# A change to a kernel

A Trainium2 kernel in raw Bass. Each change is traced through the code before it is run; then its result is given, and at the end why.

## The inputs

From the reference program:

~~~python
D_MODEL = 1024
BATCH = 1
SEQ = 512
DEPTH = 2
DEC_BATCH = 8
DEC_SEQ = 16
PAST_LEN = 512
CHUNK = 64
N_AB = (DEPTH + 1) // 2
N_ATT = DEPTH // 2
D_A = D_MODEL // 2
HEAD_A = 64
H_A = D_A // HEAD_A
DECAY_LORA = 64
AAA_LORA = 64
GATE_LORA = 128
A_COLS = 3 * D_A + DECAY_LORA + AAA_LORA + GATE_LORA
LNX_EPS = 64e-5
D_B = D_MODEL - D_A
GROUP_CH = 16
N_GROUPS = D_B // GROUP_CH
P_STATE = 64
AB_COLS = A_COLS + D_B
HEAD_DIM = 64
N_HEADS = D_MODEL // HEAD_DIM
N_KV = 4
GQ = N_HEADS // N_KV
WINDOW = 128
WIN_CHUNKS = WINDOW // CHUNK
WIN_BUF = min(WINDOW, PAST_LEN)
QKV_COLS = (N_HEADS + 2 * N_KV) * HEAD_DIM
SCALE = HEAD_DIM ** -0.5
D_FF = 4 * D_MODEL
RMS_EPS = 1e-6
kernel_name = 'hybrid_rwkv7_s5_swa_stream_step'
~~~

The reference program's inputs, by name, type and shape:

~~~text
x_prompt: float32 [1, 512, 1024]
x_sample: float32 [8, 16, 1024]
state_rwkv: float32 [1, 8, 8, 64, 64]
state_shift: float32 [1, 8, 1792]
state_ssm_re: float32 [1, 8, 32, 64]
state_ssm_im: float32 [1, 8, 32, 64]
cache_k: float32 [1, 8, 128, 4, 64]
cache_v: float32 [1, 8, 128, 4, 64]
norm_mix: float32 [2, 1024]
norm_ffn: float32 [2, 1024]
ab_w_in: float32 [1, 1024, 2304]
ab_mu: float32 [1, 1792]
rwkv_w0: float32 [1, 512]
rwkv_w2: float32 [1, 64, 512]
rwkv_a0: float32 [1, 512]
rwkv_a2: float32 [1, 64, 512]
rwkv_g2: float32 [1, 128, 512]
rwkv_k_k: float32 [1, 512]
rwkv_k_a: float32 [1, 512]
rwkv_r_k: float32 [1, 8, 64]
rwkv_lnx_w: float32 [1, 512]
rwkv_lnx_b: float32 [1, 512]
s5_lam_re: float32 [1, 32, 64]
s5_lam_im: float32 [1, 32, 64]
s5_log_dt: float32 [1, 32]
s5_b_re: float32 [1, 32, 64, 16]
s5_b_im: float32 [1, 32, 64, 16]
s5_c_re: float32 [1, 32, 16, 64]
s5_c_im: float32 [1, 32, 16, 64]
s5_d: float32 [1, 512]
s5_w_glu: float32 [1, 512, 512]
ab_w_out: float32 [1, 1024, 1024]
att_w_qkv: float32 [1, 1024, 1536]
att_q_norm: float32 [1, 64]
att_k_norm: float32 [1, 64]
att_sinks: float32 [1, 16]
att_w_out: float32 [1, 1024, 1024]
ffn_w1: float32 [2, 1024, 4096]
ffn_w2: float32 [2, 4096, 1024]
~~~

## The kernel

This version passes the check below. Parts that the changes do not touch are left out, as marked.

~~~python
from contextlib import ExitStack
import concourse.bass as bass
from concourse import mybir
F32 = mybir.dt.float32
F32R = mybir.dt.float32r
ALU = mybir.AluOpType
ACT = mybir.ActivationFunctionType
AX = mybir.AxisListType
P = 128
D = 1024
KT = D // P
NP_TOK, NB, ST = 512, 8, 16
T = NP_TOK + NB * ST
HALF = T // 2
NPAIR = 4
A_TILES = 14
ZW = 1 + NP_TOK + NB * (1 + ST)
CH = 64
NCH = NP_TOK // CH
L5 = 8
NC5 = T // L5
NCP = NP_TOK // L5
NPR5 = 16
SLOT = 2048
FF_TILES = 16
# ... lines 26 to 32 stand in the diff
N_IN, N_OUT, N_FF, N_QKV = 9, 4, 8, 6
SLOTS = N_IN + N_OUT + 4 * N_FF + N_QKV + N_OUT + 4 * N_FF
AB_ORDER = [4, 5, 6, 7, 0, 1, 2, 3]
QKV_TILES = [8, 9, 10, 11, 0, 1, 2, 3, 4, 5, 6, 7]
NORM_TILES = [t for t in QKV_TILES if t < 10]
UNITS, KV_UNITS, N_EARLY = 20, 5, 15
GAPS = (18, 36, 57, 75, 96)
IN_TILES = [12, 13, 14, 15, 16, 17, 0, 1, 4, 5, 8, 9, 2, 3, 6, 7, 10, 11]
PRM = {}
_at = 0
for _name, _n in (("mu", 14), ("w0", 4), ("a0", 4), ("k_k", 4), ("k_a", 4), ("r_k", 4), ("lnw", 4), ("lnb", 4),
                  ("g", 32), ("qn", 1), ("kn", 1), ("eps", 1), ("eps_q", 1), ("eps_ln", 1), ("halfpi", 1), ("d5", 4), ("lre", 16),
                  ("lim", 16), ("ldt", 16), ("sinkp", 16), ("sinks", 8), ("qrow", 64)):
    PRM[_name] = (_at, _n)
    _at += _n
PRM_COLS = _at
# ... lines 49 to 53 left out
C_RST = C_M16 + 16
CST_COLS = C_RST + T
def hybrid_step(nc, xT, w, prm, cst, shift, w2a2, g2, wglu, bc5, h05, s0, ckT, cv, cko, cvo,
                y, o_shift, o_srw, o_prw, o_s5p, o_s5s, o_kv, o_ck, o_cv):
    with ExitStack() as ctx:
        def sb(name, shape, dt=F32, c=ctx):
            return c.enter_context(nc.sbuf_tensor(name, shape, dt))
        PS = ctx.enter_context(nc.psum_tensor("PS", [P, 8, 512], F32))
        X = sb("X", [P, KT, T])
        WR = sb("WR", [P, 2, SLOT])
        PR = sb("PR", [P, PRM_COLS])
        CS = sb("CS", [P, CST_COLS])
# ... lines 66 to 75 left out
        WH = sb("WH", [P, 2, SLOT], F32R)
        WL = sb("WL", [P, 2, SLOT], F32R)
        with ExitStack() as c1:
            HH = sb("HH", [P, FF_TILES, T], F32R, c1)
            HL = sb("HL", [P, FF_TILES, T], F32R, c1)
            XH = sb("XH", [P, KT, T], F32R, c1)
            XL = sb("XL", [P, KT, T], F32R, c1)
        XHB, XLB = HH[:, 0:KT], HH[:, KT:2 * KT]
        with ExitStack() as c3:
# ... lines 85 to 98 left out
            with ExitStack() as c4:
# ... lines 100 to 104 left out
                BC = sb("BC", [P, 4, NPR5, 16], F32, c4)
# ... lines 106 to 109 left out
                HB = sb("HB", [P, 2, 3, NPR5, NB], F32, c4)
# ... lines 111 to 121 left out
            WG = WR[:, 0].rearrange("p (k c) -> p k c", k=4)
# ... lines 123 to 140 left out
        XF = X[:, :, :].rearrange("p k t -> p (k t)")
# ... lines 142 to 155 left out
        SPL = CS[:, C_PS * P:C_PS * P + 256]
# ... lines 157 to 172 left out
        def prm_col(name, i=0):
            return PR[:, PRM[name][0] + i:PRM[name][0] + i + 1]
        def prm_cols(name):
            return PR[:, PRM[name][0]:PRM[name][0] + PRM[name][1]]
        def cstt(i):
            return CS[:, i * P:(i + 1) * P]
        IDN, ONES, BD = cstt(C_ID), cstt(C_ONE), cstt(C_BD)
        I64 = CS[:, C_I64:C_I64 + 64]
        RST = XF[:, 2560:2560 + T]
        RSTD = CS[:, C_RST:C_RST + T]
        ROWM = CS[:, C_ROW:C_ROW + 4]
        MASK16 = CS[:, C_M16:C_M16 + 16]
        def half_mask(at):
            return CS[:, at:at + 64]
        def prompt_cols(ap2d):
            return ap2d[:, 0:NP_TOK].rearrange("p (c t) -> p t c", t=L5)
        def sample_cols(ap2d, h):
            return ap2d[:, NP_TOK:T].rearrange("p (b h t) -> p h t b", h=2, t=L5)[:, h]
# ... lines 191 to 196 stand in the diff
        wh_in = [sem("wh_in0"), sem("wh_in1")]
        unit_done = sem("unit_done")
        unit_evac = sem("unit_evac")
        sq_added = sem("sq_added")
        sq_ready, norm_sum, rms_ready = sem("sq_ready"), sem("norm_sum"), sem("rms_ready")
        xn_hi, xn_lo = sem("xn_hi"), sem("xn_lo")
        h_hi, h_lo = sem("h_hi"), sem("h_lo")
        dve_seq, act_seq = sem("dve_seq"), sem("act_seq")
        u_relayout = [sem(f"u_relayout{a}") for a in range(4)]
        ud_out = [sem(f"ud_out{a}") for a in range(4)]
        glu_w_in, s5_in = sem("glu_w_in"), sem("s5_in")
        yd_out, y_relayout = sem("yd_out"), [sem(f"y_relayout{a}") for a in range(4)]
        s5_arg, s5_fn = sem("s5_arg"), sem("s5_fn")
# ... lines 210 to 256 left out
        stages, at = {}, 0
        for name, n in (("in", N_IN), ("out", N_OUT), ("up00", N_FF), ("dn00", N_FF), ("up01", N_FF), ("dn01", N_FF),
                        ("qkv", N_QKV), ("ao", N_OUT), ("up10", N_FF), ("dn10", N_FF), ("up11", N_FF), ("dn11", N_FF)):
            stages[name] = (at, n)
            at += n
        assert at == SLOTS
# ... lines 263 to 273 left out
        TOK_ORDER, TOK_BANK = [4, 0, 1, 2, 3], [4, 5, 4, 5, 4]
# ... lines 275 to 289 left out
        def group_banks(g, at):
            n = len(GROUPS[g])
            return PS[:, BANK[g]:BANK[g] + 2, at:at + 64 * n].rearrange("p c (i k) -> p i c k", k=64)
        def wa_bank(p, low):
            return 4 if p == 0 else 6
        def kk_bank(p):
            return 5 if p == 0 else 7
        def kk_back_bank(p):
            return 4 if p == 0 else 6
        def bonus_bank(p):
            return 2 if p == 0 else 6
        def ln_bank(p):
            return 4 if p == NPAIR - 1 else 6
        def active(l):
            return [g for g in range(3) if LEVELS[g] > l]
        def lvn(p, l, g):
# ... lines 306 to 318 stand in the diff
                    sp.dma_start(WR[:, r], w[bass.ds(2 * i + r, 1)].rearrange("a p c -> p (a c)")).then_inc(w_in[r], 16)
            def load_in(n):
                sp.wait_ge(w_split, 2 * n - 2)
                sp.dma_start(WR[:, n % 2], w[n]).then_inc(w_in[n % 2], 16)
            def toeplitz(j5):
                sp.wait_ge(gs5_evac, j5 + 1)
                sp.dma_start(GD[j5], GS5).then_inc(gd_out, 16)
                sp.wait_ge(gd_out, 16 * (j5 + 1))
                if j5 > 0:
                    sp.wait_ge(y5_done, j5)
                rows = GD[j5].rearrange("(g c) x -> c g x", c=16)
                for n in range(L5):
                    sp.dma_start(TOE[16 * (7 - n):16 * (8 - n), :, 16 * n:P], rows[:, :, 0:P - 16 * n]).then_inc(toe_in, 16)
            load_in(2)
# ... lines 333 to 343 left out
            sp.wait_ge(w_split, 2 * N_IN)
            sp.dma_start(WG, wglu).then_inc(glu_w_in, 16)
            for a in range(4):
                sp.wait_ge(g_out, a + 1)
                sp.dma_start(YD[a], UC[:, a].rearrange("p g c -> p (g c)")).then_inc(yd_out, 16)
                sp.wait_ge(yd_out, 16 * (a + 1))
            for a in range(4):
                rows = YD[a].rearrange("(t c) (g n) -> g c t n", c=16, g=8)
                for g in range(8):
                    sp.dma_start(UF[16 * g:16 * g + 16, a], rows[g]).then_inc(y_relayout[a], 16)
            for k in range(KT):
                if k != 4:
                    sp.dma_start(X[:, k], xT[:, k]).then_inc(x_in[k], 16)
            sp.wait_ge(glu_done, 4)
            sp.wait_ge(cs_ready, NPAIR)
            sp.dma_start(X[:, 4], xT[:, 4]).then_inc(x_in[4], 16)
            sp.dma_start(WR[:, 0], w[N_IN + 1]).then_inc(w_in[0], 16)
            sp.wait_ge(w_split, 2 * N_IN + 2)
            sp.dma_start(WR[:, 1], w[N_IN + 2]).then_inc(w_in[1], 16)
            with sp.Fori((N_IN + 3) // 2, SLOTS // 2) as i:
                load(i)
            if SLOTS % 2:
                sp.wait_ge(w_split, 2 * (SLOTS - 2))
                sp.dma_start(WR[:, 0], w[SLOTS - 1]).then_inc(w_in[0], 16)
        @block.gpsimd
        def _(pool):
            def wslot(i):
                return w[i] if isinstance(i, int) else w[bass.ds(i, 1)].rearrange("a p c -> p (a c)")
            def split(r, k, reused):
                if reused:
                    pool.wait_ge(unit_done, 4 * k + (2 * r - 2))
                pool.dma_start(WH[:, r], wslot(2 * k + r)).then_inc(wh_in[r], 16)
                pool.wait_ge(w_in[r], 16 * k + 16)
                pool.wait_ge(wh_in[r], 16 * k + 16)
                nc.gpsimd.tensor_tensor(WL[:, r], WR[:, r], WH[:, r].bitcast(F32), ALU.subtract).then_inc(w_split, 2)
            o = sequencer(pool, pool_seq)
            gt, M, A, S_ = nc.gpsimd.tensor_tensor, ALU.mult, ALU.add, ALU.subtract
            def mix(tile, dst):
                zp = Z[:, tile, 1 + NP_TOK:ZW].rearrange("p (b t) -> p b t", b=NB)
                ds_ = dst[:, NP_TOK:T].rearrange("p (b t) -> p b t", b=NB)
                gt(dst[:, 0:NP_TOK], Z[:, tile, 0:NP_TOK], Z[:, tile, 1:1 + NP_TOK], S_)
                o(gt(ds_, zp[:, :, 0:ST], zp[:, :, 1:1 + ST], S_))
# ... lines 386 to 395 left out
                return gt(TM3[:, a].rearrange("p b (h k) -> p b h k", h=2), src.unsqueeze(1).broadcast_to(four),
                          ROWM.unsqueeze(2).unsqueeze(3).broadcast_to(four), M).then_inc(um_ready, 1)
            def rwkv():
                pool.wait_ge(mixed, 3)
                mix(0, RKV[:, 0]).then_inc(r_mixed, 1)
                pool.wait_ge(unit_done, 2 * N_IN)
                nc.gpsimd.memset(SG[:, 0], 0.0).then_inc(rwkv_zeros, 1)
                beta_kappa(0)
                for p in range(NPAIR):
                    pool.wait_ge(tr_done, 5 * p + 5)
                    pool.wait_ge(tok_ready, 5 * p + 1)
                    masked(0, TOK[:, 4, 0].rearrange("p (h k) -> p h k", h=2))
                    masked(2, TOK[:, 4, 2].rearrange("p (h k) -> p h k", h=2))
                    pool.wait_ge(au_ready, 3 * p + 1)
# ... lines 410 to 416 stand in the diff
                for r in range(2):
                    split(r, i, True)
            split(0, N_IN // 2, True)
            rwkv()
            pool.wait_ge(gh_done, 2 * NPAIR)
            pool.wait_ge(ro_done, NPAIR)
            split(1, N_IN // 2, True)
            with pool.Fori(N_IN // 2 + 1, SLOTS // 2) as i:
                for r in range(2):
                    split(r, i, True)
            if SLOTS % 2:
                split(0, SLOTS // 2, True)
        @block.tensor
        def _(pe):
# ... lines 431 to 437 stand in the diff
                last.then_inc(norm_sum, 1)
            def xn_wait(n):
                def wait(k):
                    pe.wait_ge(xn_hi, n * KT + k + 1)
                    pe.wait_ge(xn_lo, n * KT + k + 1)
# ... lines 443 to 455 stand in the diff
                            cols = slice(h * HALF, (h + 1) * HALF)
# ... lines 457 to 463 stand in the diff
                        norm(L)
            def slot(name, i, u, xh, xl, kt, first=None, between=None):
                s0 = stages[name][0]
                par = (s0 + u) % 2
                pe.wait_ge(w_split, 2 * i + 2 * (s0 + 1))
                wh = WH[:, par].rearrange("p (k c) -> p k c", k=kt)
                wl = WL[:, par].rearrange("p (k c) -> p k c", k=kt)
                for j in range(2):
                    bank = first[j] if first else 2 * j
                    if name == "in" and i == 2:
                        pe.wait_ge(unit_evac, j + 1)
                    elif bank < 4:
                        pe.wait_ge(unit_evac, 2 * i + (2 * s0 + j - 1))
                    if bank == 4:
                        pe.wait_ge(rms_ready, 1)
                    for h in (range(2) if kt == KT else [j]):
                        out = PS[:, bank + (h if kt == KT else 0), 0:HALF]
                        cols = slice(h * HALF, (h + 1) * HALF)
                        wc = slice(j * P, (j + 1) * P) if kt == KT else slice(0, P)
                        for k in range(kt):
                            mm(out, wh[:, k, wc], xh[:, k, cols], start=(k == 0), stop=False)
                            mm(out, wh[:, k, wc], xl[:, k, cols], start=False, stop=False)
                            last = mm(out, wl[:, k, wc], xh[:, k, cols], start=False, stop=(k == kt - 1))
                            if h == 1 and k == kt - 1 and between:
                                last.then_inc(unit_done, 1)
                            if between:
                                between(48 * j + 24 * h + 3 * k + 3)
                    if not between:
                        last.then_inc(unit_done, 1)
            def stage(name, xh, xl, kt, wait=None, order=None, L=None):
                if wait:
                    slot_as_ready(name, xh, xl, kt, wait, order or range(kt), L)
                    slot(name, 1, 1, xh, xl, kt)
                with pe.Fori(1 if wait else 0, stages[name][1] // 2) as i:
                    for u in range(2):
# ... lines 499 to 504 stand in the diff
                for ri in range(2):
                    for j in range(4):
                        last = tr(PS[:, 4 + ri, j * P:(j + 1) * P], M1T[:, ri, j], IDN)
                    last.then_inc(m1_transposed, 1)
            def s5_ends(j5):
                pe.wait_ge(u_relayout[j5], 16 * L5)
                pe.wait_ge(m1_ready, 2 * j5 + 2)
                for ri in range(2):
                    for j in range(4):
                        for g in range(2):
                            q = slice(64 * g, 64 * g + 64)
                            last = mm(PS[q, 4 + ri, j * NC5:(j + 1) * NC5], M1[:, ri, j, q], UC[:, j5, 4 * g + j],
                                      start=True, stop=True)
# ... lines 518 to 541 left out
            def glu(j):
# ... lines 543 to 545 left out
                for k in range(4):
                    if j == 0:
                        pe.wait_ge(y_relayout[k], 16 * 8)
                    for h in range(2):
                        last = mm(PS[:, 6 + h, 0:HALF], WG[:, k, j * P:(j + 1) * P],
# ... lines 551 to 553 left out
            def halves(bank, a, x):
                for h in range(2):
                    last = mm(PS[:, bank + h, 0:HALF], a, x[:, h * HALF:(h + 1) * HALF], start=True, stop=True)
# ... lines 557 to 559 left out
                    pe.wait_ge(lora_act, 2)
                    pe.wait_ge(lora_w_in, 16)
                    pe.wait_ge(gs5_evac, 4)
                    pe.wait_ge(xs_evac, 8)
                if p == 0 and low == 1:
                    pe.wait_ge(wa_act, 1)
                if p > 0 and low == 0:
                    pe.wait_ge(u0_ready, p)
                if p > 0 and low == 1:
                    pe.wait_ge(wa_act, 2 * p + 1)
                if p > 1 and low == 1:
                    pe.wait_ge(oc_ready, p - 1)
                r = slice(64 * low, 64 * low + 64)
                halves(wa_bank(p, low), W2[r, p * P:(p + 1) * P], TL[r, 0]).then_inc(wa_done, 1)
# ... lines 574 to 580 stand in the diff
            def beside(i):
                def part(n):
                    at = (2 * i + (n - 1) // 48, (n - 1) % 48 + 1)
                    if at in S5_AT:
                        step, *what = S5_AT[at]
                        step(*what)
                return part
            def kk(p):
                pe.wait_ge(kk_sq, p + 1)
                pe.wait_ge(wa_act, 2 * p + 2)
                for t in range(5):
                    last = mm(PS[:, kk_bank(p), 2 * t:2 * t + 2], TP[:, 4, t * P:(t + 1) * P], BD[:, 0:P:64],
                              start=True, stop=True)
                last.then_inc(kk_sum, 1)
# ... lines 595 to 648 left out
            def outputs(p):
# ... lines 650 to 655 left out
                for s in range(NB):
                    a = NP_TOK + s * ST
                    for hh in range(2):
                        last = mm(PS[half(hh), 7, a - HALF:a - HALF + ST], S0[half(hh), s], RT(p)[half(hh), a:a + ST],
                                  start=True, stop=True)
                last.then_inc(oo_done, 1)
            def by_token(p, i):
                t = TOK_ORDER[i]
                cols, b = slice(t * P, (t + 1) * P), TOK_BANK[i]
                if i >= 2:
                    pe.wait_ge(tok_ready, 5 * p + i - 1)
                tr(PS[:, b, 0:P], BETA[:, cols], IDN)
                tr(PS[:, b, P:2 * P], KAPPA(p)[:, cols], IDN)
                tr(PS[:, b, 2 * P:3 * P], RKV[:, 2, cols], IDN)
                tr(PS[:, b, 3 * P:4 * P], ARS[p % 2][:, t, 0], IDN).then_inc(tr_done, 1)
            def gram(p, g):
                n = len(GROUPS[g])
                for i, t in enumerate(GROUPS[g]):
                    for a, x in enumerate((BETA, KAPPA(p))):
                        for c, hh in QUADS:
                            at, tok = 256 * i + P * a, slice(t * P + 64 * c, t * P + 64 * c + 64)
                            last = mm(PS[half(c), BANK[g] + hh, at:at + P], x[half(hh), tok], ARS[p % 2][half(hh), t, :, half(c)],
                                      start=True, stop=True)
                last.then_inc(gram_done, 1)
            def first_level(p, g):
                pe.wait_ge(gm_ready, 3 * p + g + 1)
                for i, t in enumerate(GROUPS[g]):
# ... lines 683 to 687 left out
            def values_in(p):
# ... lines 689 to 693 left out
                for t in range(5):
                    for hh in range(2):
                        at, gm = P * (t % 4) + 64 * hh, gm_at(t, hh, 2)
                        for c in range(2):
                            last = mm(PS[half(c), 6 + t // 4, at:at + 64], GM[half(c), gm:gm + 64], TOK[half(c), t, 2, half(hh)],
                                      start=True, stop=True)
                last.then_inc(u0_done, 1)
            def level_x(p, l):
                for g in active(l):
                    pe.wait_ge(*((tt_first, 3 * p + g + 1) if l == 0 else (tt_ready, lvn(p, l - 1, g) + 1)))
                    for i, t in enumerate(GROUPS[g]):
                        for hh in range(2):
                            at, gm, t0 = P * i + 64 * hh, gm_at(t, hh, 0), tt_at(t, 0, hh)
                            for c in range(2):
                                last = mm(PS[half(c), BANK[g], at:at + 64], GM[half(c), gm:gm + 64], TT[half(c), t0:t0 + 64],
                                          start=True, stop=True)
                    last.then_inc(lx_done, 1)
            def level_t(p, l):
                for g in active(l):
                    pe.wait_ge(xm_ready, lvn(p, l, g) + 1)
                    for i, t in enumerate(GROUPS[g]):
                        for hh in range(2):
                            xm, t1 = xm_at(t, hh), tt_at(t, 1, hh)
                            if l + 1 < LEVELS[g]:
                                at = 256 * i + 64 * hh
                                for c in range(2):
                                    mm(PS[half(c), BANK[g] + 1, at:at + 64], TT[half(c), t1:t1 + 64], XM[half(c), xm:xm + 64],
                                       start=True, stop=True)
                            at = 256 * i + P + 64 * hh
                            for c in range(2):
                                last = mm(PS[half(c), BANK[g] + 1, at:at + 64], XM[half(c), xm:xm + 64], TT[half(c), t1:t1 + 64],
                                          start=True, stop=True)
                    last.then_inc(lt_done, 1)
            def tile_au(p, g):
                pe.wait_ge(tt_ready, lvn(p, LEVELS[g] - 1, g) + 1)
                pe.wait_ge(u0_ready, p + 1)
                for i, t in enumerate(GROUPS[g]):
                    for hh in range(2):
                        at, t1 = 256 * i + P * hh, tt_at(t, 1, hh)
                        for c in range(2):
                            last = mm(PS[half(c), BANK[g], at:at + P], TT[half(c), t1:t1 + 64], TOK[half(c), t, 3:5, half(hh)],
                                      start=True, stop=True)
                last.then_inc(au_done, 1)
            def reads(p, g):
                for i, t in enumerate(GROUPS[g]):
# ... lines 739 to 742 left out
            def tile_gh(p, g):
                pe.wait_ge(au_ready, 3 * p + g + 2)
                reads(p, g)
                for i, t in enumerate(GROUPS[g]):
                    at, ah = 256 + 64 * i, 384 + 64 * i
                    for c, hh in QUADS:
                        mm(PS[half(hh), BANK[g] + c, at:at + 64], AU[half(c), t, hh, 0], TOK[half(c), t, 0, half(hh)],
# ... lines 750 to 898 left out
            def query_sums(p):
                pe.wait_ge(qk_sq, 2 * p + 4)
                for m in range(2):
                    for t in range(5):
                        at = 10 * m + 2 * t
                        last = mm(PS[:, 2, at:at + 2], SC[:, m, t * P:(t + 1) * P], BD[:, 0:P:64], start=True, stop=True)
# ... lines 905 to 992 left out
            def ao_part(j, ks):
                s0 = stages["ao"][0]
                wh = WH[:, s0 % 2].rearrange("p (k c) -> p k c", k=KT)
                wl = WL[:, s0 % 2].rearrange("p (k c) -> p k c", k=KT)
                wc = slice(j * P, (j + 1) * P)
                for k in ks:
                    pe.wait_ge(o_lo, KV_UNITS * (k // 2 + 1))
                    for h in range(2):
                        out, cols = PS[:, 2 * j + h, 0:HALF], slice(h * HALF, (h + 1) * HALF)
                        mm(out, wh[:, k, wc], XHB[:, k, cols], start=(k == 0), stop=False)
                        mm(out, wh[:, k, wc], XLB[:, k, cols], start=False, stop=False)
                        last = mm(out, wl[:, k, wc], XHB[:, k, cols], start=False, stop=(k == KT - 1))
                    if k == KT - 1:
                        last.then_inc(unit_done, 1)
            def qkv_attention():
# ... lines 1008 to 1013 left out
                pe.wait_ge(w_split, 2 * AO + 2)
# ... lines 1015 to 1043 left out
            def mlp(l, n):
                stage(f"up{l}0", XH, XL, KT, xn_wait(n), L=n - 1)
# ... lines 1046 to 1067 left out
        def _(act):
            o = sequencer(act, act_seq)
            fn = nc.scalar.activation
            def halves(bank):
                return PS[:, bank:bank + 2, 0:HALF]
            def h2(ap):
                return ap.rearrange("p (h t) -> p h t", h=2)
            def norm(L, n):
                xh = XHB if L == 0 else XH
                for k in range(KT):
                    if L == 0:
                        if k == 0:
                            act.wait_ge(params_in, 16)
                            fn(S5[:, 0], prm_cols("ldt"), ACT.Exp).then_inc(s5_fn, 1)
                        act.wait_ge(x_in[k], 16)
                    else:
                        act.wait_ge(unit_evac, NORM_UNIT[L](k))
                    fn(xh[:, k], X[:, k], ACT.Copy, scale=prm_col("g", 8 * L + k)).then_inc(xn_hi, 1)
# ... lines 1086 to 1095 stand in the diff
                act.wait_ge(unit_evac, a + 3)
                act.dma_start(UD[a], UF[:, a].rearrange("p t n -> p (t n)")).then_inc(ud_out[a], 16)
            def u_in(a):
                if a == 0:
                    act.wait_ge(xn_lo, KT)
                    act.wait_ge(sq_ready, KT)
                act.wait_ge(ud_out[a], 16)
                rows = UD[a].rearrange("(g c) (t n) -> t c g n", c=16, t=L5)
                for t in range(L5):
                    act.dma_start(UC[16 * (7 - t):16 * (8 - t), a], rows[t]).then_inc(u_relayout[a], 16)
            def s5_scalars():
                act.wait_ge(s5_arg, 1)
                fn(S5[:, 4], S5[:, 2], ACT.Exp)
                fn(S5[:, 10], S5[:, 2], ACT.Exp, scale=float(L5))
                fn(S5[:, 8], S5[:, 6], ACT.Sin)
                fn(S5[:, 9], S5[:, 7], ACT.Sin, bias=prm_col("halfpi"), scale=-1.0).then_inc(s5_fn, 1)
# ... lines 1112 to 1154 left out
            def in_stage():
# ... lines 1156 to 1182 left out
                act.dma_start(RST, cst[:, C_RST:CST_COLS]).then_inc(rst_in, 16)
                act.wait_ge(hs_ready, 4)
                act.dma_start(o_s5p, HE[:, :, :]).then_inc(stored, 16)
                act.dma_start(o_s5s, HB[:, :, 2]).then_inc(stored, 16)
# ... lines 1187 to 1222 left out
            def tile_au(p, at, g):
                t0, n = GROUPS[g][0], len(GROUPS[g])
                act.wait_ge(au_done, 3 * p + at + 1)
                fn(AU[:, t0:t0 + n].rearrange("p i h a k -> p (i h a k)"), PS[:, BANK[g], 0:256 * n],
                   ACT.Copy).then_inc(au_ready, 1)
            def tile_o0(p):
                act.wait_ge(ro_done, p + 1)
                fn(O0.rearrange("p (i c k) -> p i c k", c=2, k=64), PS[:, 6:8, 0:HALF].rearrange("p c (i k) -> p i c k", k=64),
# ... lines 1231 to 1240 left out
            def tiles(p):
# ... lines 1242 to 1245 left out
                for i, t in enumerate(TOK_ORDER):
# ... lines 1247 to 1253 left out
                act.dma_start(S0[:, :, :], s0[p]).then_inc(s0_in, 16)
# ... lines 1255 to 1356 left out
            def qkv_attention():
# ... lines 1358 to 1383 left out
                    if q >= 1:
                        exps(q - 1)
                    if n == 2 and p < 3:
                        square(4 + 2 * p)
                    if q == 6:
                        cached_keys(2)
                    if q == 15:
                        act.wait_ge(unit_done, end_unit("qkv"))
                        cached_keys(3)
                out_high(17)
                transposed(18)
                out_high(18)
                transposed(19)
                out_high(19)
# ... lines 1398 to 1405 stand in the diff
            in_stage()
            rwkv()
            norm(1, 2)
            hidden("up00", 0)
            hidden("up01", 1)
            norm(2, 3)
            qkv_attention()
            norm(3, 4)
            act.wait_ge(stored, 16 * 7)
            hidden("up10", 2)
            hidden("up11", 3)
            for k in range(KT):
                act.wait_ge(unit_evac, unit0("dn11") + 2 * k + 2)
                act.dma_start(y[:, k], X[:, k]).then_inc(stored, 16)
            act.wait_ge(stored, 16 * (KT + 2 + 2 + 2 + 1))
        @block.vector
        def _(dve):
# ... lines 1423 to 1425 left out
            M, A, S_ = ALU.mult, ALU.add, ALU.subtract
            def h2(ap):
                return ap.rearrange("p (h t) -> p h t", h=2)
            def halves(bank):
                return PS[:, bank:bank + 2, 0:HALF]
            def norm_low(L, n, k):
                xh, xl = (XHB, XLB) if L == 0 else (XH, XL)
                if L == 0:
                    dve.wait_ge(x_in[k], 16)
                dve.wait_ge(xn_hi, n * KT + k + 1)
                stt(xl[:, k], X[:, k], prm_col("g", 8 * L + k), xh[:, k].bitcast(F32), M, S_).then_inc(xn_lo, 1)
                add_square(L, k)
            def rstd(L):
                dve.wait_ge(rms_ready, L + 1)
                o(v.reciprocal(RSTD, RSTD))
            def evac_in(u):
                dve.wait_ge(unit_done, u + 1)
                tile, bank = IN_TILES[u], {2: 6, 3: 4}.get(u, 2 * (u % 2))
                ps, c0 = [PS[:, bank, 0:HALF], PS[:, bank + 1, 0:HALF]], NP_TOK - HALF
                if tile < A_TILES:
                    tt(Z[:, tile, 1:1 + HALF], ps[0], RSTD[:, 0:HALF], M)
                    tt(Z[:, tile, 1 + HALF:1 + NP_TOK], ps[1][:, 0:c0], RSTD[:, HALF:NP_TOK], M)
                    zs = Z[:, tile, 1 + NP_TOK:ZW].rearrange("p (b t) -> p b t", b=NB)
                    last = tt(zs[:, :, 1:1 + ST], ps[1][:, c0:HALF].rearrange("p (b t) -> p b t", b=NB),
                              RSTD[:, NP_TOK:T].rearrange("p (b t) -> p b t", b=NB), M)
                else:
                    uf, c5 = UF[:, tile - A_TILES], HALF // L5
                    tt(uf[:, :, 0:c5], ps[0].rearrange("p (c t) -> p t c", t=L5),
                       RSTD[:, 0:HALF].rearrange("p (c t) -> p t c", t=L5), M)
                    tt(uf[:, :, c5:NCP], ps[1][:, 0:c0].rearrange("p (c t) -> p t c", t=L5),
                       RSTD[:, HALF:NP_TOK].rearrange("p (c t) -> p t c", t=L5), M)
                    us, rs = [x.rearrange("p (b h t) -> p h t b", h=2, t=L5) for x in (ps[1][:, c0:HALF], RSTD[:, NP_TOK:T])]
                    for h in range(2):
                        last = tt(uf[:, :, NCP + h * NB:NCP + (h + 1) * NB], us[:, h], rs[:, h], M)
                last.then_inc(unit_evac, 1)
            def add_square(L, k):
                dve.wait_ge(sq_ready, L * KT + k + 1)
                if k == 1:
                    tt(SC[:, 3], SC[:, 0], SC[:, 1], A).then_inc(sq_added, 1)
                if k > 1:
                    dve.wait_ge(sq_added, (KT - 1) * L + k - 1)
                    tt(SC[:, 3], SC[:, 3], SC[:, k % 2], A).then_inc(sq_added, 1)
            def cmul(outs, a, b, tmp):
# ... lines 1469 to 1472 left out
                for r_out, i_out, pick in outs:
                    tt(r_out, pick(tmp[0]), pick(tmp[1]), S_)
# ... lines 1475 to 1489 left out
            def s5_scalars():
                s = [S5[:, i] for i in range(16)]
                dve.wait_ge(s5_fn, 1)
                o(ts(s[1], prm_cols("lre"), -1e-4, None, ALU.min))
                o(tt(s[2], s[1], s[0], M))
                o(tt(s[3], prm_cols("lim"), s[0], M))
                o(ts(s[5], s[3], 1.0 / 6.283185307179586, ROUND, M, A))
                o(ts(s[5], s[5], -ROUND, None, A))
                o(stt(s[6], s[5], -TWO_PI_HI, s[3], M, A))
                o(stt(s[6], s[5], -TWO_PI_LO, s[6], M, A))
                o(ts(s[6], s[6], 3.1415925, -3.1415925, ALU.min, ALU.max))
                stt(s[7], s[6], -1.0, s[6], M, ALU.max).then_inc(s5_arg, 1)
                yield
                dve.wait_ge(s5_fn, 2)
                v.memset(PW[:, 0, :, 0:1], 1.0)
                o(v.memset(PW[:, 1, :, 0:1], 0.0))
                o(tt(PW[:, 0, :, 1], s[4], s[9], M))
                o(tt(PW[:, 1, :, 1], s[4], s[8], M))
                yield
                for k in (1, 2, 4):
                    a = [PW[:, ri, :, 1:k + 1] for ri in range(2)]
                    b = [PW[:, ri, :, k:k + 1].broadcast_to((P, NPR5, k)) for ri in range(2)]
                    cmul([(PW[:, 0, :, k + 1:2 * k + 1], PW[:, 1, :, k + 1:2 * k + 1], ident)], a, b, tmps((NPR5, k)))
                    yield
            def s5_inputs():
# ... lines 1515 to 1526 left out
                o(tt(s[14], s[14], s[15], S_))
# ... lines 1528 to 1530 left out
                dve.wait_ge(s5_in, 32)
                coef = [s[13].unsqueeze(2).broadcast_to((P, NPR5, 16)), s[14].unsqueeze(2).broadcast_to((P, NPR5, 16))]
                cmul([(BB[:, 0], BB[:, 1], ident)], coef, [BC[:, 0], BC[:, 1]], tmps((NPR5, 16)))
# ... lines 1534 to 1550 left out
            def s5_powers(j5):
# ... lines 1552 to 1563 left out
                tt(m1t[0], t[0], t[1], S_)
                tt(m1t[1], t[2], t[3], A).then_inc(m1t_ready, 1)
                dve.wait_ge(m1t_ready, j5 + 1)
            def s5_outs(j5):
# ... lines 1568 to 1570 left out
                b = [BC[:, 2 + ri, pr].unsqueeze(2).broadcast_to(shape) for ri in range(2)]
# ... lines 1572 to 1579 left out
                tt(CL(j5)[:, 0].rearrange("p j t c -> p (j t c)"), TM[:, 0, 0:n], TM[:, 1, 0:n], S_)
                stt(CL(j5)[:, 1].rearrange("p j t c -> p (j t c)"), TM[:, 2, 0:n], -1.0, TM[:, 3, 0:n], M, S_).then_inc(cl_ready, 1)
# ... lines 1582 to 1588 left out
            def s5_samples(j5):
# ... lines 1590 to 1593 left out
                v.tensor_copy(HS[:, :, :, NCP:NCP + NB], HB[:, :, 0, pr])
                for h in range(2):
                    tt(a, HB[:, :, h, pr], p8[0], M)
                    o(tt(b, HB[:, :, h, pr], p8[1], M))
                    tt(a[:, 0], a[:, 0], b[:, 1], S_)
# ... lines 1599 to 1602 left out
                    o(tt(HB[:, :, h + 1, pr], a, xs, A))
            def s5_states(j5):
# ... lines 1605 to 1613 left out
                o(tt(a[:, 1], a[:, 1], b[:, 0], S_))
# ... lines 1615 to 1622 left out
                for ri, op in ((0, S_), (1, A)):
# ... lines 1624 to 1627 left out
            def mix(tile, dst):
                zp = Z[:, tile, 1 + NP_TOK:ZW].rearrange("p (b t) -> p b t", b=NB)
                ds_ = dst[:, NP_TOK:T].rearrange("p (b t) -> p b t", b=NB)
                tt(dst[:, 0:NP_TOK], Z[:, tile, 0:NP_TOK], Z[:, tile, 1:1 + NP_TOK], S_)
                o(tt(ds_, zp[:, :, 0:ST], zp[:, :, 1:1 + ST], S_))
# ... lines 1633 to 1656 left out
            def decay_sums(p):
# ... lines 1658 to 1665 left out
                tt(T1, T2, T1, S_).then_inc(cs_ready, 1)
# ... lines 1667 to 1722 left out
                dve.wait_ge(ln_sum, 3 * p + 3)
                tt(Z[:, p, 0:T].rearrange("p (h t) -> p h t", h=2), halves(ln_bank(p)), h2(LC(p)), M).then_inc(ab_out, 1)
            def in_stage(steps):
                tables, inputs, turns = steps, s5_inputs(), s5_turns()
                dve.wait_ge(xn_lo, KT)
                v.memset(TOE[:, :, :], 0.0)
                o(v.memset(BBP[:, :, :, :], 0.0))
                next(tables)
                rstd(0)
                next(tables)
                next(tables)
                evac_in(0)
                next(turns)
                next(tables)
# ... lines 1737 to 1748 stand in the diff
                evac_in(6)
                next(turns)
                next(turns)
                evac_in(7)
                s5_powers(1)
                s5_kernel(0)
                next(turns)
                dve.wait_ge(ud_out[1], 16)
                o(v.memset(HS[:, :, :, 0:1], 0.0))
                o(v.memset(RHO[:, :, 0:1], 0.0))
                evac_in(8)
                s5_states(0)
                s5_outs(1)
                s5_powers(2)
                evac_in(9)
# ... lines 1764 to 1766 left out
                evac_in(10)
                s5_states(1)
                evac_in(11)
                s5_powers(3)
                evac_in(12)
# ... lines 1772 to 1774 left out
                evac_in(13)
                s5_states(2)
                evac_in(14)
# ... lines 1778 to 1781 left out
                evac_in(15)
# ... lines 1783 to 1788 left out
                evac_in(16)
                rates(0)
                bonus_terms(0)
                evac_in(17)
# ... lines 1793 to 1859 left out
            def sample_gs(p, a):
# ... lines 1861 to 1863 left out
                at = (256, 0)[a]
                ps = PS[:, 4:6, at:at + 256].rearrange("p c (b k) -> p c b k", b=4)
# ... lines 1866 to 1964 left out
            def ab_low(k):
                dve.wait_ge(xn_hi, KT + AB_ORDER.index(k) + 1)
                if k < 4:
                    tt(XLB[:, k], Z[:, k, 0:T], XHB[:, k].bitcast(F32), S_).then_inc(xn_lo, 1)
                else:
                    hi = XHB[:, k].bitcast(F32)
                    stt(prompt_cols(XLB[:, k]), GO5[k - 4][:, :, 0:NCP], 0.25, prompt_cols(hi), M, S_)
                    for h in range(2):
                        last = stt(sample_cols(XLB[:, k], h), GO5[k - 4][:, :, NCP + h * NB:NCP + (h + 1) * NB], 0.25,
                                   sample_cols(hi, h), M, S_)
                    last.then_inc(xn_lo, 1)
            def add_tiles(name, L):
                dve.wait_ge(unit_evac, unit0(name))
                for k in range(KT):
                    u = unit0(name) + k
                    dve.wait_ge(unit_done, u + 1)
                    xk = h2(X[:, k])
                    if name == "out" or k == 0:
                        dve.wait_ge(x_in[k], 32)
                    else:
                        dve.wait_ge(x_in[k], 48)
                    tt(xk, halves(2 * (k % 2)), xk, A).then_inc(unit_evac, 1)
                    norm_low(L, NORM_AT[L], k)
            def add_halves_norm(name, L):
                u0 = unit0(name)
                dve.wait_ge(unit_evac, u0)
                for k in range(KT):
                    for j in range(2):
                        dve.wait_ge(unit_done, u0 + 2 * k + j + 1)
                        xk = X[:, k, j * HALF:(j + 1) * HALF]
                        tt(xk, PS[:, 2 * j, 0:HALF], xk, A).then_inc(unit_evac, 1)
                    norm_low(L, NORM_AT[L], k)
            def add_halves(name):
                u0 = unit0(name)
                dve.wait_ge(unit_evac, u0)
                with dve.Fori(0, KT) as i:
                    for j in range(2):
                        dve.wait_ge(unit_done, 2 * i + (u0 + j + 1))
                        xk = X[:, bass.ds(i, 1), j * HALF:(j + 1) * HALF].rearrange("p a t -> p (a t)")
                        tt(xk, PS[:, 2 * j, 0:HALF], xk, A).then_inc(unit_evac, 1)
            def hidden(name, hidx):
                u0, b = unit0(name), FF_TILES * hidx
                with dve.Fori(0, FF_TILES // 2) as i:
                    for j in range(2):
# ... lines 2009 to 2012 left out
                        tt(HL[:, m].rearrange("p a t -> p (a t)"), SC[:, 2 + j],
                           HH[:, m].rearrange("p a t -> p (a t)").bitcast(F32), S_).then_inc(h_lo, 1)
# ... lines 2015 to 2064 left out
            def less_max(i):
# ... lines 2066 to 2073 left out
                o(v.tensor_reduce(sm[0], ps, AX.X, ALU.max))
# ... lines 2075 to 2078 left out
                tt(sm[2], sm[1], sink, S_).then_inc(sm_sub, 1)
# ... lines 2080 to 2085 left out
            def out_low(i):
# ... lines 2087 to 2089 left out
                tt(dst, ps, hi.bitcast(F32), S_).then_inc(o_lo, 1)
# ... lines 2091 to 2121 left out
                        over_sum(q - 1)
                    if q in (6, 16):
                        new_keys(2 + q // 16)
                out_low(17)
                out_low(18)
                out_low(19)
            dve.wait_ge(z_edge, 16)
            v.tensor_copy(Z[:, :, 0:1], ZL[:, :, 0:1])
            zt = Z[:, :, 1 + NP_TOK:ZW].rearrange("p a (b t) -> p a b t", b=NB)
            v.tensor_copy(zt[:, :, :, 0], ZL[:, :, 1:1 + NB])
            dve.wait_ge(params_in, 16)
            o(ts(HP[:, :], PR[:, PRM["w0"][0]:PRM["w0"][0] + 8], 0.5, None, M))
            o(ts(SK[:, :], PR[:, PRM["sinkp"][0]:PRM["sinkp"][0] + 24], -1.0, None, M))
            steps = s5_scalars()
# ... lines 2136 to 2141 stand in the diff
            rstd(1)
            hidden("up00", 0)
            add_halves("dn00")
            hidden("up01", 1)
            add_halves_norm("dn01", 2)
            rstd(2)
            qkv_attention()
            add_tiles("ao", 3)
            rstd(3)
            for hf in range(2):
                hidden(f"up1{hf}", 2 + hf)
                add_halves(f"dn1{hf}")
SHAPES = [(P, KT, T), (P, A_TILES, 1 + NB), (NPAIR, P, NB, 64), (NPAIR, P, 64), (P, 2, NPR5), (P, 2, NPR5, NB),
          (P, 2, 2, 256), (NB, 112 * 256), (NB, 112 * 256)]
# ... lines 2156 to 2173 left out
def cols(a):
    return a.reshape(-1, P).T
def kernel(**inputs):
# ... lines 2177 to 2189 left out
    order = np.arange(512).reshape(4, 4, 2, 16).transpose(0, 2, 1, 3).reshape(512)
    w_ab = x["ab_w_in"][0]
    w_in = up(np.concatenate([w_ab[:, :A_TILES * P], w_ab[:, A_TILES * P + order]], axis=1))[[6, 7, 8, 0, 2, 4, 1, 3, 5]]
    slots = [w_in, up(x["ab_w_out"][0][np.concatenate([np.arange(512), 512 + order])])]
# ... lines 2194 to 2204 left out
    parts = [cols(x["ab_mu"][0])]
    parts += [cols(x[n][0]) for n in ("rwkv_w0", "rwkv_a0", "rwkv_k_k", "rwkv_k_a")]
    parts += [cols(x["rwkv_r_k"][0].reshape(-1)), cols(x["rwkv_lnx_w"][0]), cols(x["rwkv_lnx_b"][0])]
    parts += [cols(x[n][l]) for l in range(2) for n in ("norm_mix", "norm_ffn")]
    parts += [np.tile(x["att_q_norm"][0], 2)[:, None], np.tile(x["att_k_norm"][0], 2)[:, None]]
    parts += [const(1e-6), const(64e-6), const(64e-5), const(np.pi / 2), cols(x["s5_d"][0]), pairs(x["s5_lam_re"][0]), pairs(x["s5_lam_im"][0]),
# ... lines 2211 to 2214 left out
    prm = np.concatenate(parts, axis=1)
    bc5 = np.stack([pairs(x["s5_b_re"][0]), pairs(x["s5_b_im"][0]), pairs(x["s5_c_re"][0].transpose(0, 2, 1)),
                    pairs(x["s5_c_im"][0].transpose(0, 2, 1))], axis=1)
    h05 = np.stack([pairs(x[n][0].transpose(1, 2, 0)) for n in ("state_ssm_re", "state_ssm_im")], axis=1)
    s0 = x["state_rwkv"][0].reshape(NB, NPAIR, 2, 64, 64).transpose(1, 2, 4, 0, 3)
# ... lines 2220 to 2223 left out
    arrays = dict(
        xT=tok.T.reshape(KT, P, T).transpose(1, 0, 2), w=w, prm=prm, cst=constants(), shift=shift,
        w2a2=np.concatenate([x["rwkv_w2"][0], x["rwkv_a2"][0]], axis=0), g2=x["rwkv_g2"][0],
        wglu=x["s5_w_glu"][0][order][:, order].reshape(4, P, 512).transpose(1, 0, 2), bc5=bc5, h05=h05,
        s0=s0.reshape(NPAIR, P, NB, 64), ckT=ckT, cv=cv[:, 64:].reshape(NB, 64, 256).transpose(1, 0, 2),
# ... lines 2229 to 2232 left out
    args += [nc.dram_tensor(f"out_{i}", s, F32, kind="ExternalOutput").ap() for i, s in enumerate(SHAPES)]
# ... lines 2234 to 2251 left out
~~~

## The check

Each version is built for the chip and then run in the instruction-level simulator with its race detector on. The run must end, and the outputs must be finite and agree with the reference within bounds. A version can fail by a data race, a semaphore race, a deadlock, NaN or inf, wrong values, a read of memory that it has not written, or a refusal by the build. The simulator fills memory that was never written with NaN and refuses most reads of bytes that still belong to an earlier tile.

## Change 1, to the kernel above

~~~diff
--- before.py
+++ after.py
@@ -26,7 +26,7 @@
 KEYS = 80
 EXPM05 = 0.6065306597126334
 GELU_C = 0.7978845608028654
-LORA_AT = ((17, 21), (17, 39))
+LORA_AT = ((17, 21), (17, 30))
 GELU_ROOT = 0.044715 ** 0.5
 TWO_PI_HI, TWO_PI_LO = 6.28125, 0.0019353071795864769
 ROUND = 12582912.0
@@ -191,6 +191,7 @@
         def sem(name):
             return ctx.enter_context(nc.semaphore(name))
         params_in, cst_in, rst_in = sem("params_in"), sem("cst_in"), sem("rst_in")
+        ones_in = sem("ones_in")
         x_in = [sem(f"x_in{k}") for k in range(KT)]
         w_in = [sem("w_in0"), sem("w_in1")]
         w_split = sem("w_split")
@@ -306,13 +307,14 @@
             return p * LV_PAIR + sum(len(active(m)) for m in range(l)) + active(l).index(g)
         @block.sync
         def _(sp):
-            for k in range(KT):
-                if k == 1:
-                    sp.dma_start(PR[:, :], prm).then_inc(params_in, 16)
-                    sp.dma_start(WR[:, 0], w[0]).then_inc(w_in[0], 16)
+            sp.dma_start(PR[:, :], prm).then_inc(params_in, 16)
+            sp.dma_start(X[:, 0], xT[:, 0]).then_inc(x_in[0], 16)
+            sp.dma_start(WR[:, 0], w[0]).then_inc(w_in[0], 16)
+            for k in range(1, KT):
                 sp.dma_start(X[:, k], xT[:, k]).then_inc(x_in[k], 16)
-            sp.dma_start(CS[:, 0:C_RST], cst[:, 0:C_RST]).then_inc(cst_in, 16)
+            sp.dma_start(CS[:, 0:2 * P], cst[:, 0:2 * P]).then_inc(ones_in, 16)
             sp.dma_start(WR[:, 1], w[1]).then_inc(w_in[1], 16)
+            sp.dma_start(CS[:, 2 * P:C_RST], cst[:, 2 * P:C_RST]).then_inc(cst_in, 16)
             def load(i):
                 for r in range(2):
                     sp.wait_ge(w_split, 4 * i + (2 * r - 2))
@@ -410,7 +412,9 @@
                     masked(1, AU[:, 4, :, 1])
                     if p + 1 < NPAIR:
                         beta_kappa(p + 1)
-            split(0, 0, False)
+            pool.dma_start(WH[:, 0], w[0]).then_inc(wh_in[0], 16)
+            pool.wait_ge(wh_in[0], 16)
+            pool.wait_ge(w_split, 2)
             split(1, 0, False)
             pool.wait_ge(cst_in, 16)
             with pool.Fori(1, N_IN // 2) as i:
@@ -431,7 +435,7 @@
             mm, tr = nc.tensor.matmul, nc.tensor.transpose
             def norm(L):
                 if L == 0:
-                    pe.wait_ge(cst_in, 16)
+                    pe.wait_ge(ones_in, 16)
                 pe.wait_ge(sq_added, (KT - 1) * (L + 1))
                 for h in range(2):
                     last = mm(PS[:, 4 + h, 0:HALF], ONES, SC[:, 3, h * HALF:(h + 1) * HALF], start=True, stop=True)
@@ -443,13 +447,22 @@
                 return wait
             def slot_as_ready(name, xh, xl, kt, wait, order, L=None):
                 s0 = stages[name][0]
-                pe.wait_ge(w_split, 2 * s0 + 2)
+                if name == "in":
+                    pe.wait_ge(wh_in[0], 16)
+                else:
+                    pe.wait_ge(w_split, 2 * s0 + 2)
                 wh = WH[:, s0 % 2].rearrange("p (k c) -> p k c", k=kt)
                 wl = WL[:, s0 % 2].rearrange("p (k c) -> p k c", k=kt)
                 if s0 > 0:
                     pe.wait_ge(unit_evac, 2 * s0)
                 for n, k in enumerate(order):
                     wait(n)
+                    if name == "in" and n == 1:
+                        pe.wait_ge(w_split, 2)
+                        for j in range(2):
+                            for h in range(2):
+                                mm(PS[:, 2 * j + h, 0:HALF], wl[:, order[0], j * P:(j + 1) * P],
+                                   xh[:, order[0], h * HALF:(h + 1) * HALF], start=False, stop=False)
                     for j in range(2):
                         for h in (range(2) if kt == KT else [j]):
                             out = PS[:, 2 * j + (h if kt == KT else 0), 0:HALF]
@@ -457,7 +470,8 @@
                             wc = slice(j * P, (j + 1) * P) if kt == KT else slice(0, P)
                             mm(out, wh[:, k, wc], xh[:, k, cols], start=(n == 0), stop=False)
                             mm(out, wh[:, k, wc], xl[:, k, cols], start=False, stop=False)
-                            last = mm(out, wl[:, k, wc], xh[:, k, cols], start=False, stop=(n == kt - 1))
+                            if name != "in" or n > 0:
+                                last = mm(out, wl[:, k, wc], xh[:, k, cols], start=False, stop=(n == kt - 1))
                         if n == kt - 1:
                             last.then_inc(unit_done, 1)
                     if L is not None and n == (KT - 1 if L == 0 else 2):
@@ -499,6 +513,8 @@
                         slot(name, 2 * i + u, u, xh, xl, kt)
             def s5_transposes(j5):
                 pe.wait_ge(m1t_ready, j5 + 1)
+                if j5 == 0:
+                    pe.wait_ge(cst_in, 16)
                 if j5 > 0:
                     pe.wait_ge(gs5_evac, j5)
                     pe.wait_ge(xs_evac, 2 * j5)
@@ -574,7 +590,7 @@
             S5_AT = {(7, 3): (s5_transposes, 0), (7, 27): (s5_ends, 0), (8, 12): (s5_kernel, 0), (8, 48): (s5_transposes, 1),
                      (9, 45): (s5_ends, 1), (10, 33): (s5_kernel, 1), (12, 9): (s5_transposes, 2), (12, 18): (s5_ends, 2),
                      (13, 39): (s5_kernel, 2), (14, 18): (s5_transposes, 3), (14, 39): (s5_ends, 3), (15, 30): (s5_kernel, 3)}
-            for j5, at in enumerate(((10, 18), (13, 15), (15, 15), (17, 6))):
+            for j5, at in enumerate(((10, 27), (13, 15), (15, 15), (17, 6))):
                 for j in range(4):
                     S5_AT[at[0], at[1] + 9 * j] = (s5_y, j5, j)
             S5_AT[LORA_AT[0]], S5_AT[LORA_AT[1]] = (wa, 0, 0), (wa, 0, 1)
@@ -1086,10 +1102,12 @@
                     if k >= 2:
                         act.wait_ge(sq_added, (KT - 1) * L + max(1, k - 2))
                     fn(SC[:, k % 2], X[:, k], ACT.Square).then_inc(sq_ready, 1)
-                    if L == 0 and k == 1:
-                        s5_scalars()
                     if L == 2 and k > 0:
                         act.dma_start(XD[:, k], X[:, k]).then_inc(x_spilled, 16)
+                if L == 0:
+                    act.dma_start(BC[:, :, :, :], bc5).then_inc(s5_in, 16)
+                    act.dma_start(HB[:, :, 0], h05).then_inc(s5_in, 16)
+                    s5_scalars()
                 act.wait_ge(norm_sum, L + 1)
                 fn(h2(RSTD), halves(4), ACT.Sqrt, bias=prm_col("eps"), scale=1.0 / D).then_inc(rms_ready, 1)
             def u_out(a):
@@ -1398,8 +1416,6 @@
                 for k in range(1, KT):
                     act.dma_start(X[:, k], XD[:, k]).then_inc(x_in[k], 16)
             act.dma_start(ZL[:, :, :], shift).then_inc(z_edge, 16)
-            act.dma_start(BC[:, :, :, :], bc5).then_inc(s5_in, 16)
-            act.dma_start(HB[:, :, 0], h05).then_inc(s5_in, 16)
             norm(0, 0)
             act.dma_start(o_ck, cko).then_inc(stored, 16)
             act.dma_start(o_cv, cvo).then_inc(stored, 16)
@@ -1737,12 +1753,12 @@
                 evac_in(1)
                 evac_in(2)
                 next(inputs)
+                evac_in(3)
                 next(inputs)
-                evac_in(3)
+                evac_in(4)
                 next(turns)
                 next(turns)
                 next(turns)
-                evac_in(4)
                 s5_powers(0)
                 evac_in(5)
                 s5_outs(0)
@@ -2136,6 +2152,10 @@
             next(steps)
             for k in range(KT):
                 norm_low(0, 0, k)
+                if k == 0:
+                    dve.wait_ge(w_in[0], 16)
+                    dve.wait_ge(wh_in[0], 16)
+                    tt(WL[:, 0], WR[:, 0], WH[:, 0].bitcast(F32), S_).then_inc(w_split, 2)
             in_stage(steps)
             rwkv()
             add_tiles("out", 1)
~~~

### Trace

**Step 1, hunks in order.**
- `LORA_AT` second entry moves from (17, 39) to (17, 30).
- New semaphore `ones_in`.
- Sync queue: PR first, then X[0], WR[0], and the other X tiles. CS is split into columns 0:2P (`ones_in`) and 2P:C_RST (`cst_in`).
- Pool: `split(0, 0, False)` becomes the WH[0] DMA, a wait on `wh_in[0]`, and a wait for `w_split` 2.
- PE `norm(0)` waits for `ones_in`.
- PE `slot_as_ready` for "in": starts on `wh_in[0]`, and the first tile's low-weight product moves to n == 1 (banks 0 to 3).
- `s5_transposes(0)` gains a `cst_in` wait.
- `S5_AT`: the start of `s5_y(0, ·)` moves from (10, 18) to (10, 27).
- ACT `norm`: the BC and HB loads and `s5_scalars()` go after the k loop.
- DVE `in_stage`: `evac_in(3)` and `evac_in(4)` come earlier.
- DVE: WL[0] subtraction after `norm_low(0, 0, 0)`.

**Step 2, the first split and `w_split`.** Can two engines' increments be confused? DVE waits for `w_in[0]` 16 and `wh_in[0]` 16, writes WL[0] and adds 2. Pool waits for `w_split` 2 before `split(1, 0, False)`, whose subtraction adds 2 more, giving 4. `load_in(2)` waits for 2, so WR[0] is replaced only after DVE has read it; slot 3's load waits for 4. The increments form a chain. The next WH[0] DMA is `split(0, 1, True)`, which waits for `unit_done` 4·1 − 2 = 2, after PE's first slot. The DVE operands are fp32 SBUF views with an F32R output, the form `norm_low` also uses. The casting DMA stays on Pool, as the Trainium skill's DMA page requires of casts. No fault here.

**Step 3, PE's first slot by hand.** n = 0: `wait(0)` needs `xn_hi` 1 and `xn_lo` 1. For j, h in 0..1, banks 0, 1, 2, 3 get wh·xh with start=True and wh·xl. n = 1: after `w_split` 2, four products `wl[:, order[0]]`·`xh[:, order[0]]` accumulate into the same banks, then three products each for k = 1. n = 7: the wl product carries stop=True and `last` is bound, giving `unit_done` 1 and 2. `order` is `range(8)`, which can be indexed. The start flag is used once per bank, so its clearing of the bits hurts nothing. Does DVE reach its increment before PE needs it? It needs `sq_ready` 1 from ACT's k = 0 and the two weight loads, none of which needs PE. The sum is complete.

**Step 4, ACT's moved work.** Is there a cycle? DVE's first `next(steps)` needs only `s5_fn` 1, given by ACT at k = 0, and raises `s5_arg` 1. ACT's loop needs `sq_added` from `norm_low`. After the loop ACT issues BC and HB and raises `s5_fn` to 2. DVE's next table step comes after `xn_lo` 8, so ACT can reach its part independently. The consumer of BC still waits for `s5_in` 32, and both loads keep their increments. The regions were loaded before everything earlier, so nobody else could own them until that consumer. Order is kept.

**Step 5, the split constants.** PE's norm reads ONES, and `s5_transposes` reads IDN; PE has waited for `ones_in`, and before its first transposes for `cst_in`, so both pieces are covered there. DVE formerly inherited the CS load through PE's norm. Now it inherits it through Pool: `pool.wait_ge(cst_in, 16)` precedes the split that makes `w_split` 6, slot 2 needs 6, and `evac_in(4)` needs `unit_done` 5. Readers after `evac_in(4)` are ordered. Whether the `next(inputs)` parts before it read CS beyond 2P stands in left-out lines, so that remains open. The offsets C_ONE and C_ID are also left out.

**Step 6, DVE's order.** `evac_in(4)` needs slot 2: `w_split` 6, `unit_evac` 1 and 2, and the `in` loads. None waits on the turns. Unit 4 writes UF[:, 2] from banks 0 and 1, and `u_out(2)` waits for `unit_evac` 5, reached in sequence. No cycle shows in this move.

**Step 7, the `S5_AT` schedule.** The loop is `S5_AT[at[0], at[1] + 9 * j] = (s5_y, j5, j)`.
- j5 = 0: (10, 27), (10, 36), (10, 45), (10, 54).
- j5 = 1: (13, 15), 24, 33, 42.
- j5 = 2: (15, 15), 24, 33, 42.
- j5 = 3: (17, 6), 15, 24, 33.

LORA sits at (17, 21) and (17, 30). `s5_kernel` 1 at (10, 33) and `s5_kernel` 3 at (15, 30) collide with nothing.

Is every key reachable? `slot` calls `between(48 * j + 24 * h + 3 * k + 3)`, so n runs 3, 6, ..., 96. `beside` forms `(2 * i + (n - 1) // 48, (n - 1) % 48 + 1)`. For slot i = 5: n = 27 gives (10, 27); n = 45 gives (10, 45); n = 48 gives (10, 48); n = 51 gives (11, 3); n = 54 gives (11, 6); n = 96 gives (11, 48). The second number never exceeds 48. The key (10, 54) is never looked up: the test `if at in S5_AT` looks for (11, 6), which is absent, and passes silently. Before the change the last key was (10, 45). Between the assignments and `beside` no printed line folds the keys. So `s5_y(0, 3)` is never emitted.

**Step 8, what the missing call does.** The body of `s5_y` is left out, so where its increment sits is unseen. The consumers are visible in part: `toeplitz(j5)` on the sync queue does `sp.wait_ge(y5_done, j5)` before reloading TOE, and the GLU input is gated by `g_out`, counted per j5 up to 4. If each call increments, the total is one short; if only j = 3 increments, the group's signal is absent. For j5 = 1, `toeplitz(1)` needs `y5_done` 1, meaning group 0 complete. Without it, `toe_in` for group 1 stops, PE's `s5_y(1, 0)` at (13, 15) cannot get its operand, and DVE stays waiting for group 0's outputs. A later group's increment cannot fill in, because it lies behind that same TOE reload. Sync, PE and DVE then stand still. Were the signal given in some unseen way without j = 3, the columns of that quarter would be stale or wrong instead.

**Step 9, the other shifted key.** `wa(0, 1)` at (17, 30) waits for `wa_act` 1, fed by ACT after `wa(0, 0)` at (17, 21). It also needs `gs5_evac` 4 and `xs_evac` 8, both waited for already at (17, 21). It writes banks 6 and 7, with `s5_y(3, ·)` interleaved; the banks of `s5_y` are left out. It does not come into play if unit 13 is never passed.

**Step 10, weighing.** The certain fault is the dropped `s5_y(0, 3)`: key (10, 54) lies beyond the 48 positions of a unit, on every schedule. Its first visible effect should be a wait never met, around `y5_done` and `toe_in`. Possible but unproven are a race on CS through an early `next(inputs)`, and wrong values if the missing call carried no signal. The forecast is a hang.

Verdict before the run: it deadlocks (chance of passing: 4 in 100).

### Result

The version deadlocked.

~~~text
DeadlockException: Deadlock detected!
simulate(): machine quiescent with 35 timeline(s) still parked — deadlock:
  core 0 I-1082: parked on SemWait { wait: SyncWait { sync_type: semaphore, id: 118, ant_name: Some("unit_evac"), wait_mode: sem_ge_imm, wait_value: Some(11), wait_reg: None }, receive_overhead_ns: 29 }
  core 0 I-10949: parked on SemWait { wait: SyncWait { sync_type: semaphore, id: 160, ant_name: Some("g_sq"), wait_mode: sem_ge_imm, wait_value: Some(1), wait_reg: None }, receive_overhead_ns: 7 }
[cut]
~~~

## Trying a fix

Step 7's unreachable key (10, 54). The message is cut; its `unit_evac` 11 matches slot 6's first wait, raised by `evac_in(10)`; `g_sq` 1 is likely group 0's output. All four keys must fit; start 21 is the latest collision-free start, keeping the old order around `s5_kernel(1)`.

~~~diff
--- before.py
+++ after.py
@@ -591,5 +591,5 @@
                      (9, 45): (s5_ends, 1), (10, 33): (s5_kernel, 1), (12, 9): (s5_transposes, 2), (12, 18): (s5_ends, 2),
                      (13, 39): (s5_kernel, 2), (14, 18): (s5_transposes, 3), (14, 39): (s5_ends, 3), (15, 30): (s5_kernel, 3)}
-            for j5, at in enumerate(((10, 27), (13, 15), (15, 15), (17, 6))):
+            for j5, at in enumerate(((10, 21), (13, 15), (15, 15), (17, 6))):
                 for j in range(4):
                     S5_AT[at[0], at[1] + 9 * j] = (s5_y, j5, j)
~~~

Keys 21, 30, 39 and 48 are multiples of 3 within unit 10, so `beside` reaches all four. `s5_kernel(1)` at 33 stays between the second and third, as before the change. Two risks remain: `wa(0, 1)` at (17, 30) now waits for `wa_act` 1 before `s5_y(3, 3)`, although `wa_bank` gives it banks 4 and 5, and left-out lines may read constants early. Neither is shown, so a pass is likelier than not. Chance of passing: 77 in 100.

The patched version passed the check.

The run confirms that with start 21 the program ends with correct outputs in the simulator; the patched version was not run on a chip. The patch cures the fault, giving up only part of the delay: 21 instead of 27, still later than 18. "slot 6's first wait" is false: the `w_split` wait precedes it. The `g_sq` reading was a guess at left-out lines. Folding overflowing keys into the next unit might be another mend, untested.

## Why change 1 failed

A step placed in `S5_AT` is emitted only if `beside` forms its exact key, whose second number is a multiple of 3 up to 48. The rule comes from the code. Before the change the start of 18 ended at 45, within that range; the start of 27 ended at 54, so `s5_y(0, 3)` was never emitted. A chip would be harmed too: the instructions of that step are absent from the program, and the Trainium skill's page "Debugging Trainium Hangs" lists unsatisfiable semaphore waits as a cause (not run).

The trace in hindsight. The trace's forecast of a hang was right, and step 7 decided it.

Step 6 asks too much where it lists `unit_evac` 2: `evac_in(4)` waits for `unit_done` 5, which the first half of slot 2 gives after `unit_evac` 1, and 2 is the wait of the second half. Step 9 is false in "It writes banks 6 and 7": `wa_bank` returns 4 for p = 0, so `halves` writes banks 4 and 5. Step 8 places PE's stop at "`s5_y(1, 0)` at (13, 15)"; the message fits a stop earlier, on entering unit 12.

Step 8's account of the increment rested on left-out lines, and the path from the missing call to the waits in the message lies there too. Step 4's claim about the BC and HB regions is sound: before the change both loads stood ahead of `norm(0, 0)`, and their data had to survive until the consumer. The patched version passed with the rest of the change kept, which settles for the simulator the doubts about the CS split, the early `next(inputs)` and `wa(0, 1)` at (17, 30).

To carry over. When a start position in a table of interleaved steps moves, compute every derived key up to the last and test it against the range and stride the lookup can produce, since a membership test drops an unreachable key silently.
